# A change to a kernel

A Trainium2 kernel in raw Bass. Each change is traced through the code before it is run; then its result is given, and at the end why.

## The inputs

From the reference program:

~~~python
D_MODEL = 1024
BATCH = 1
SEQ = 512
DEPTH = 2
GRID_W = 64
CTX_LEN = 256
D_MIX = D_MODEL
BRANCH_W = D_MIX // 2
A_HEADS = 8
A_QK = BRANCH_W // (2 * A_HEADS)
A_V = 2 * A_QK
CONV_W = 3
C_HEADS = 8
C_HEAD_DIM = BRANCH_W // C_HEADS
NA_KH = 8
NA_KW = 16
D_GROUPS = 8
D_GROUP_W = BRANCH_W // D_GROUPS
Q_BLOCK = 128
ROPE_BASE = 10000.0
EPS = 1e-6
N_EVEN = (DEPTH + 1) // 2
N_ODD = DEPTH // 2
EVEN_IN = 8 * BRANCH_W
ODD_IN = 6 * BRANCH_W
DEPTH_2 = 1
SSD_HEADS = 8
SSD_HEAD_DIM = 64
SSD_D = SSD_HEADS * SSD_HEAD_DIM
SSD_GROUPS = 2
SSD_STATE = 128
SSD_CONV = 4
SSD_CHUNK = 128
SSD_CONV_DIM = SSD_D + 2 * SSD_GROUPS * SSD_STATE
SSD_COLS = SSD_D + SSD_CONV_DIM + SSD_HEADS
RWKV_HEADS = 8
RWKV_HEAD_DIM = 64
RWKV_D = RWKV_HEADS * RWKV_HEAD_DIM
DECAY_LORA = 64
AAA_LORA = 64
GATE_LORA = 128
RWKV_COLS = 3 * RWKV_D + DECAY_LORA + AAA_LORA + GATE_LORA
RWKV_GN_EPS = 64e-5
D_MIX_2 = SSD_D + RWKV_D
D_IN = SSD_COLS + RWKV_COLS
D_FF = 2816
FFN_CONV = 3
NORM_EPS = 1e-6
def setup_inputs(seed=0):
    out = dict(first_inputs(seed))
    for name, value in second_inputs(seed + 1).items():
        if name != "x":
            out[name + "_2"] = value
    return out
def setup_inputs(seed=0):
    import zlib
    import numpy as np
    out = dict(_drawn_inputs(seed))
    spreads = {}
    factors = {'lam_a': 8.0,
     'rpb_c': 6.343,
     'ssd_conv_b_2': 3.525,
     'ssd_d_2': 3.027,
     'rwkv_w2_2': 8.0,
     'rwkv_a0_2': 4.118,
     'rwkv_k_k_2': 3.667,
     'rwkv_k_a_2': 2.803,
     'rwkv_ln_w_2': 3.634,
     'rwkv_ln_b_2': 8.0,
     'ffn_conv_b_2': 3.793}
    for name, (base, spread) in spreads.items():
        noise = np.random.default_rng([zlib.crc32(name.encode()), seed]).standard_normal(out[name].shape)
        drawn = base * np.exp(spread * noise) if base else spread * noise
        out[name] = __import__('jax').numpy.asarray(drawn.astype(out[name].dtype))
    for name, factor in factors.items():
        out[name] = (out[name] * factor).astype(out[name].dtype)
    return out
~~~

## The kernel

This version passes the check below. Parts that the changes do not touch are left out, as marked.

~~~python
import math
from contextlib import ExitStack
import concourse.bass as bass
import numpy as np
from concourse import mybir
F32 = mybir.dt.float32
F32R = mybir.dt.float32r
ALU = mybir.AluOpType
ACT = mybir.ActivationFunctionType
AX = mybir.AxisListType
P = 128
D = 1024
KD = D // P
S = 512
# ... lines 15 to 19 left out
BW = 512
FT = BW // P
EPS = 1e-6
BANK = 512
A_HEADS = 8
# ... lines 25 to 35 left out
RW_CHUNK = 64
# ... lines 37 to 41 left out
    def __init__(self, eng, sem, base=0):
        self.eng, self.sem, self.base, self.n = eng, sem, base, 0
# ... lines 44 to 50 left out
class Env:
    def at(self, name, shape, dtype, offset):
        return self.nc.alloc_sbuf_tensor_at(name, shape, dtype, offset=offset)
# ... lines 54 to 56 left out
    def chunk_parts(self, name):
        return [self.at(f"{name}_weight_parts{s}", [P, 2, KD, CW], F32R, self.parts_at + s * 8 * KD * CW) for s in range(2)]
# ... lines 59 to 70 left out
def bank(env, b, width=BANK, at=0):
    return env.PS[:, b * BANK + at : b * BANK + at + width]
CW = 256
# ... lines 74 to 76 left out
        self.env, self.prefix, self.offset = env, prefix, offset
# ... lines 78 to 81 left out
class Ring:
    def __init__(self, env, name, source, chunks, parts, ahead=False):
        self.env, self.nc, self.source, self.chunks, self.parts = env, env.nc, source, chunks, parts
        self.hi_done, self.lo_done = env.semaphore(name + "_weights_hi"), env.semaphore(name + "_weights_lo")
# ... lines 86 to 88 left out
        env.raw_count[0] += 16 * ((chunks - 1) // 2)
        env.raw_count[1] += 16 * (chunks // 2 - 1)
# ... lines 91 to 97 left out
    def load_rest(self, sp):
        if self.chunks >= 4:
            with sp.Fori(1, self.chunks // 2) as i:
                for s in range(2):
                    self.load(sp, 2 * i + s, s)
        if self.chunks % 2:
            self.load(sp, self.chunks - 1, 0)
    def prefetch_next(self, sp, following):
        for s in range(2):
            sp.wait_ge(self.lo_done, self.chunks - (self.chunks - 1 - s) % 2)
# ... lines 108 to 120 left out
    def all_lo(self, pool, first=0):
        with pool.Fori(first, self.chunks // 2) as i:
            for s in range(2):
                self.lo(pool, 2 * i + s, s)
        if self.chunks % 2:
            self.lo(pool, self.chunks - 1, 0)
    def transposed(self, s, f, out, tokens, cols=P):
        env = self.env
# ... lines 129 to 137 left out
        env = self.env
# ... lines 139 to 147 left out
def weight_halves(env, name, offsets, order=(0, 1)):
    wide = [env.at(f"{name}_half{i}", [P, 2, KD, BANK], F32R, offset) for i, offset in enumerate(offsets)]
    return wide, [wide[order[c // 2]][:, :, :, c % 2 * CW : (c % 2 + 1) * CW] for c in range(D // CW)]
def split_hi(env, mix, g, t, tok=None):
    tok = env.tok if tok is None else tok
    return env.nc.scalar.copy(tok[:, 0, g * FT : (g + 1) * FT, t * P : (t + 1) * P], mix[g][:, :, t * P : (t + 1) * P])
def split_lo(env, eng, mix, g, t, tok=None):
# ... lines 155 to 158 left out
def stage_out(env, name, streams, mix, ring, wide, next_ring, lead, home_free, junk, first_side=0, split_tiles=1, begun=0):
# ... lines 160 to 165 left out
    sem = lambda n: env.semaphore(f"{name}_{n}")
    mix_hi, mix_lo, product, squared, based, root_ready, gated, added = (
        sem("mix_hi"), sem("mix_lo"), sem("product"), sem("squared"), sem("based"), sem("root"), sem("gated"), sem("added"))
    resquared, reroot, inverse, scaled, turned, affine_done, hi_done, lo_done, step = (
        sem("resquared"), sem("reroot"), sem("inverse"), sem("scaled"), sem("turned"), sem("affine"), sem("hi_done"), sem("lo_done"),
        sem("step"))
# ... lines 172 to 182 left out
    with nc.Block() as block:
        @block.sync
        def _(sp):
            for s in range(2):
                sp.wait_ge(ring.lo_done, ring.chunks - 1 + s)
                sp.dma_start(env.raw[s][:], next_ring.source[s]).then_inc(env.raw_in[s], 16)
        @block.gpsimd
        def _(pool):
            for c in range(2, ring.chunks):
# ... lines 192 to 195 left out
        def _(act):
# ... lines 197 to 199 left out
            def square(i, h):
                if done[i, h] > 1:
                    act.wait_ge(squared, done[i, h] - 1)
                act.wait_ge(product, done[i, h])
# ... lines 204 to 229 left out
            for i in range(0, tiles, 2):
                if i == tiles - 2:
                    for s in range(2):
                        next_ring.hi(act, 0, s, home_free and (product, home_free))
# ... lines 234 to 247 left out
        def _(pe):
            def multiply(i, h, turned_tile=None):
# ... lines 250 to 264 left out
                m.then_inc(product, 1)
# ... lines 266 to 291 left out
        def _(dve):
# ... lines 293 to 325 left out
            for i in range(0, tiles, 2):
# ... lines 327 to 329 left out
                affine(i)
                if i < tiles - 2:
                    lo(i)
                invert(i + 1)
                affine(i + 1)
                if i == tiles - 2:
# ... lines 336 to 342 stand in the diff
        for j in range(4):
            m = env.nc.tensor.matmul(
                env.PS[32 * j : 32 * (j + 1), b * BANK + at : b * BANK + at + MW], cond[:, k, :], slot[:, k, j * MW : (j + 1) * MW],
                start=k == 0, stop=k == KD - 1)
    return m
def mod_columns(env, b, mod_row, chunks):
    halves = env.ident[:].rearrange("p (k x) -> p k x", x=2 * 32)
    for i, n in enumerate(chunks):
        for h in range(2):
            out = env.PS[h * MW : (h + 1) * MW, b * BANK + 4 * i : b * BANK + 4 * (i + 1)].rearrange("p (k r) -> p k r", r=2)
            m = env.nc.tensor.matmul(out, mod_row[:, n * MW : (n + 1) * MW], halves[:, :, 32 * h : 32 * h + 2], start=True, stop=True)
# ... lines 354 to 362 left out
def load_even_head(eng, head, parts, stack, arrived, which=(0, 1)):
    r = head % (P // A_QK)
    rows = slice(r * A_QK, (r + 1) * A_QK)
    for part in which:
        for j, z in ((0, 2 * part), (1, part), (0, 2 * part + 1), (1, part + 2)):
            source = parts[part][j]
            source = source[rows, 0::2, :] if source.shape[1] == FT else source[rows]
            eng.dma_start(stack[head % 2][z * A_QK : (z + 1) * A_QK, j].bitcast(F32), source.bitcast(F32)).then_inc(arrived[head % 2], 16)
def stage_even_mixer(env, ring, out_ring, wide, pT, vN, taps, homes, mix):
    nc, A = env.nc, env.A
    EARLY, TILES = 2 * EVEN_EARLY, 2 * (EVEN_EARLY + EVEN_LATE)
    GROUP = P // A_QK
    UNITS = A_HEADS * NT
    PAIRS, HEAD_PAIRS = UNITS // 2, NT // 2
    LED = 3
    SPLITS = 15, 16, 17, 18
    SQUARES = 40, 42, 44, 49
    with ExitStack() as ctx:
        sem = lambda n: env.semaphore("even_" + n)
        sb = lambda n, shape: ctx.enter_context(nc.sbuf_tensor("mixer_" + n, shape, F32))
        front = Region(env, "front", homes["turned"])
        cond, npre = front("cond", [P, KD, 32]), front("npre", [P, 2, KD, 2])
        lam, lam_t, lam_s, ss = front("lam", [P, 4, A_QK]), front("lam_t", [P, A_QK]), front("lam_s", [P, 2]), front("ss", [P, NT])
        slot_bytes = 4 * KD * CW
        slot_homes = [env.tok_at + s * slot_bytes for s in range(4)] + [env.parts_at + (2 + s) * slot_bytes for s in range(2)]
        slot_homes += [homes["head_hi"], homes["pT"] + 8 * NT * D]
        slots = [nc.alloc_sbuf_tensor_at(f"front_w{n}", [P, KD, CW], F32, offset=at) for n, at in enumerate(slot_homes)]
        flat = pT[:].rearrange("p n t -> p (n t)")
# ... lines 391 to 397 stand in the diff
        tables = env.at("front_tables", [P, 2, S], F32, homes["gate2"])
        swapped = [env.at(f"front_swapped{j}", [P, S], F32, homes["gates"] + 4 * S * j) for j in range(2)]
        exchange = env.at("front_exchange", [P, P], F32, homes["gates"] + 8 * S)
        conv = pT[:, E_Q * FT, :]
        stack = [env.at(f"da_stack{h}", [P, 2, 2, ST], F32R, homes[("x", "gate2")[h]]) for h in range(2)]
        ex_one = env.at("da_exp_one", [P, ST], F32, homes["x"] + 16 * ST)
        ex_zero = [env.at(f"da_exp_zero{b}", [P, ST], F32, homes["gates"] + 4 * ST * b) for b in range(2)]
        atT = [env.at(f"da_turned{b}", [P, ST], F32, homes["turned"] + 4 * ST * b) for b in range(2)]
        head_hi = [env.at(f"da_head_hi{j}", [P, 2, ST], F32R, homes["head_hi"] + 8 * ST * j) for j in range(2)]
        head_lo = [env.at(f"da_head_lo{j}", [P, FT, ST], F32R, homes["pT"] + 4 * (E_Q + j) * FT * ST) for j in range(2)]
        small = Region(env, "da", homes["x"] + 20 * ST)
# ... lines 409 to 411 left out
        head_sq = env.at("da_squares", [P, FT, ST], F32, homes["head_hi"])
        root = env.at("da_root", [P, P], F32, homes["turned"])
        head_mean = env.at("da_head_mean", [P, 64], F32, homes["turned"] + 4 * ST)
# ... lines 415 to 418 left out
        w_in = [sem(f"w_mod_in{n}") for n in range(MOD_FIRST)]
        mod_ready, mod_added, cols_ready, affine = sem("mod_ready"), sem("mod_added"), sem("cols_ready"), sem("affine")
        lam_dot, lam_exp, step = sem("lam_dot"), sem("lam_exp"), sem("step")
        squares, mean_ready, root_ready, inverse_ready, scaled, scaled_c, turned_in, raw_even, raw_odd = (
            sem("squares"), sem("mean"), sem("root"), sem("inverse"), sem("scaled"), sem("scaled_c"), sem("turned_in"), sem("raw_even"),
            sem("raw_odd"))
        normed_x, normed_c_even, normed_c_odd = sem("normed_x"), sem("normed_c_even"), sem("normed_c_odd")
# ... lines 426 to 432 stand in the diff
        stacked, scores_ready = env.even_stacked, [sem(f"scores{m}") for m in range(2)]
        max_ready, exp_done, combined, turned = [sem(f"max{m}") for m in range(2)], [sem(f"exp{m}") for m in range(2)], sem("combined"), sem("turned")
        turned_out, pv_ready, o_out, unit_step = sem("turned_out"), sem("pv"), sem("o_out"), sem("unit_step")
        squared, mean_made, bias_made, o_mean, o_root, inverted, spread_ready, o_normed, mixed_hi, x_back = (
            sem("squared"), sem("mean_made"), sem("bias_made"), sem("o_mean"), sem("o_root"), sem("inverted"), sem("spread"), sem("o_normed"),
            sem("mixed_hi"), sem("x_back"))
# ... lines 439 to 443 left out
        x_bank = lambda n: bank(env, 6 if n >= EARLY else (6, 5)[n % 2])
        c_bank = lambda n: bank(env, 7 if n >= EARLY else (7, 4)[n % 2], L)
        v_bank = lambda n: bank(env, 6 + n % 2, CW)
        vjobs = [(s, t) for s in range(2) for t in range(NT)]
        V_LED = len(vjobs) - LED - 1
# ... lines 449 to 452 left out
        second_parts = lambda part, f: ring.parts[1][:, part, :, f * P : (f + 1) * P]
        job_part = lambda j, part: env.tok[:, part, jobs[j][1], job_cols(j)]
        home = lambda n: (E_Q, E_K, E_G, E_G, E_Z, E_Z, E_G)[n // FT] * FT + n % FT
        product = lambda n: n // FT in (3, 5)
        copies = lambda n: sum(not product(i) for i in range(n))
# ... lines 458 to 464 stand in the diff
        sum_column = lambda hh, qt: hh // 2 * 16 + 2 * qt + hh % 2
        spread_banks, gate_banks = (4, 0, 2, 4), (0, 4, 2)
        score = lambda m, n: env.PS[:, 2 * m * BANK : 2 * m * BANK + n]
        def x_made(eng, n):
            eng.wait_ge(*((tile_ready, n + 1) if n < EARLY else (x_ready, n - EARLY + 1)))
        def c_made(eng, n):
            eng.wait_ge(*((tile_ready, n + 1) if n < EARLY else (c_ready, n - EARLY + 1)))
# ... lines 472 to 474 left out
        with nc.Block() as block:
            @block.sync
            def _(sp):
                def weights(c):
                    sp.dma_start(env.raw[c % 2][:], A["w_in_even"][c]).then_inc(env.raw_in[c % 2], 16)
                def head(h):
                    if h >= 2:
                        sp.wait_ge(scores_ready[1], NT * (h - 1))
                    if h == GROUP:
                        sp.wait_ge(head_lo_done, 8)
                    lo = [head_lo[j][:, h // GROUP :: 2, :] for j in range(2)]
                    load_even_head(sp, h, [[head_hi[j][:] for j in range(2)], lo], stack, stacked)
                sp.dma_start(cond[:], A["cond"]).then_inc(cond_in, 16)
                sp.dma_start(env.X[:], A["x"].rearrange("(t p) d -> p t d", p=P)).then_inc(x_in, 16)
                sp.dma_start(env.CX[:], A["ctx"].rearrange("(t p) d -> p t d", p=P)).then_inc(c_in, 16)
                for n in range(MOD_FIRST):
                    if n == 3:
                        weights(0)
                    sp.dma_start(slots[n][:], A["w_mod"][n]).then_inc(w_in[n], 16)
                weights(1)
                sp.dma_start(tables[:], A["rope"]).then_inc(tables_in, 16)
                sp.dma_start(exchange[:], A["rope_swap"]).then_inc(tables_in, 16)
                sp.wait_ge(scaled, TX)
                sp.wait_ge(scaled_c, TC)
                for c in range(2, EVEN_EARLY + 4):
                    sp.wait_ge(ring.lo_done, c - 1)
# ... lines 501 to 529 stand in the diff
                for g, l in ((2, 1), (0, 0)):
                    sp.dma_start(env.gate[g], A["norm_post"][l].partition_broadcast(P)).then_inc(gates_in, 16)
                sp.dma_start(env.X[:], A["x"].rearrange("(t p) d -> p t d", p=P)).then_inc(x_back, 16)
                sp.dma_start(env.CX[:], A["ctx"].rearrange("(t p) d -> p t d", p=P)).then_inc(x_back, 16)
                out_ring.load_rest(sp)
                sp.wait_ge(x_back, 32)
            @block.gpsimd
            def _(pool):
# ... lines 538 to 548 left out
                for c in range(2, ring.chunks):
# ... lines 550 to 552 left out
                for t in range(EVEN_BEGUN):
# ... lines 554 to 556 left out
            def _(pe):
# ... lines 558 to 633 left out
                def spread(f):
                    if f == 0:
                        pe.wait_ge(inverted, 1)
                    elif f == 1:
                        pe.wait_ge(rows_read, 1)
# ... lines 639 to 647 left out
                def begin_out(i):
# ... lines 649 to 652 left out
                    else:
                        pe.wait_ge(rows_read, 3)
# ... lines 655 to 658 left out
                def gate_row(i):
# ... lines 660 to 664 left out
                    mod_rows(env, gate_banks[i], gate_rows, (4, 0, 0)[i], (0, 1, 0)[i]).then_inc(rows_ready, 1)
                def mod(n):
# ... lines 667 to 669 left out
                    mod_product(env, n % 2, cond, slots[n]).then_inc(mod_ready, 1)
# ... lines 671 to 685 left out
                def token_lo(k, f):
                    pe.wait_ge(lo_x, k + 1)
                    pe.wait_ge(lo_c, k + 1)
                    for out, (a, b) in ((x_bank(f), (0, S)), (c_bank(f), (S, ST))):
                        m = nc.tensor.matmul(
                            out, ring.parts[0][:, 0, k, f * P : (f + 1) * P], env.tok[:, 1, k, a:b], start=False, stop=k == KD - 1)
# ... lines 692 to 701 stand in the diff
                mod(1)
                columns(0)
                mod(2)
                columns(1)
                for j in range(KD):
                    turn_in(j)
# ... lines 708 to 740 left out
                late_mod(0)
                exchanged(0)
                for n in range(2, EARLY):
                    s, f = n // 2 % 2, n % 2
                    if f == 0:
                        pe.wait_ge(ring.lo_done, chunk(n) + 1)
                    if n == 2:
                        pe.wait_ge(first_half_lo, 1)
                    pe.wait_ge(x_out, n - 1)
                    if product(n - 2):
                        pe.wait_ge(c_multiplied, products(n - 1))
# ... lines 752 to 758 stand in the diff
                    if t == 0:
                        pe.wait_ge(ring.lo_done, EVEN_EARLY + s + 1)
# ... lines 761 to 780 stand in the diff
                half = 2 * LED
                for n in range(EARLY, TILES):
                    s, f = n // 2 % 2, n % 2
                    if f == 0:
                        pe.wait_ge(ring.lo_done, chunk(n) + 1)
                    if n == EARLY:
# ... lines 787 to 789 left out
                    for c, out, tokens, ready in ((0, x_bank(n), slice(0, S), x_ready), (1, c_bank(n), slice(S, ST), c_ready)):
                        if c and n == EARLY:
                            pe.wait_ge(v_out, len(vjobs))
                        elif c and product(n - 1):
                            pe.wait_ge(c_multiplied, products(n))
                        elif c:
                            pe.wait_ge(c_copied, copies(n))
                        for k in range(KD):
                            for i, (wp, tp) in enumerate(PASSES):
# ... lines 799 to 803 left out
                                work = (n - EARLY) * (X_WORK + C_WORK) + c * X_WORK + (2 - c) * (3 * k + i + 1)
                                if half < 2 * (UNITS + 2) and half <= issued(work):
# ... lines 806 to 818 left out
                for i in range(EVEN_BEGUN):
                    begin_out(i)
            @block.scalar
            def _(act):
# ... lines 823 to 833 left out
                nc.scalar.activation(cond[:], cond[:], ACT.Silu).then_inc(cond_ready, 1)
# ... lines 835 to 859 left out
                for q in range(KD // 2):
                    act.wait_ge(affine, MOD_FIRST // 2 + 1 + q)
# ... lines 862 to 868 left out
                def copied(n):
# ... lines 870 to 872 left out
                    nc.scalar.copy(pT[:, home(n), S:ST], c_bank(n)).then_inc(c_copied, 1)
# ... lines 874 to 876 left out
                def head_split(n, late):
                    j, m = divmod(n, 2)
                    nc.scalar.activation(
                        head_hi[j][:, m, :], pT[:, (E_Q + j) * FT + 2 * m + late, :], ACT.Copy, scale=(A_QK**-0.5, 1.0)[j]).then_inc(head_hi_done, 1)
# ... lines 881 to 926 left out
                for n in range(EARLY):
                    if not product(n):
                        copied(n)
                    if n == 3 * FT - 1:
                        act.wait_ge(x_out, n + 1)
                        act.wait_ge(c_copied, copies(n + 1))
                        gated(0, FT)
# ... lines 934 to 940 stand in the diff
                            head_split(i, 0)
                nc.scalar.activation(warm[:], env.eps[:], ACT.Exp)
                ring.hi(act, EVEN_EARLY // 2 + 1, 0, (v_ready, NT))
                for u in range(LED):
                    unit_steps(u)
                ring.hi(act, EVEN_EARLY // 2 + 1, 1, (v_ready, 2 * NT))
                for u in range(LED, UNITS + 2):
# ... lines 948 to 953 left out
                            act.wait_ge(stacked[1], 16 * 8 * 2)
                        head_split(SPLITS.index(u), 1)
                    for n in range(EARLY, TILES):
                        if u == c_after(n):
                            if not product(n):
                                copied(n)
# ... lines 960 to 966 stand in the diff
                            if f:
                                act.wait_ge(conv_step, 5 * f)
                            else:
                                act.wait_ge(stacked[1], 16 * 8 * 2)
                                act.wait_ge(stacked[0], 16 * 8 * 2)
# ... lines 972 to 978 left out
                act.wait_ge(x_ready, TILES - EARLY)
                for t in range(EVEN_BEGUN):
                    split_hi(env, mix, 1, t, env.out_tok).then_inc(mixed_hi, 1)
                for n, a in ((TILES - 2, 0), (TILES - 1, FT - 1)):
# ... lines 983 to 985 left out
                    act.wait_ge(c_copied, copies(n + 1))
                    gated(a, FT - 1 if a == 0 else FT)
            @block.vector
            def _(dve):
# ... lines 990 to 994 left out
                def affines(l, b, done):
                    cols = bank(env, b, 4 * MOD_FIRST).rearrange("p (j k r) -> p j k r", j=2, k=KD)
# ... lines 997 to 1001 left out
                def affine_part(n):
# ... lines 1003 to 1005 left out
                    if n < MOD_FIRST // 2:
# ... lines 1007 to 1065 left out
                for q in range(KD // 2):
                    dve.wait_ge(affine, MOD_FIRST // 2 + 1 + q)
# ... lines 1068 to 1079 left out
                def late_sum(n):
                    dve.wait_ge(late_ready, n + 1)
                    added(MOD_FIRST + n, n % 2).then_inc(late_added, 1)
# ... lines 1083 to 1089 left out
                def x_evacuated(n):
# ... lines 1091 to 1094 left out
                    if product(n):
# ... lines 1096 to 1098 left out
                def c_evacuated(n):
                    tile = pT[:, home(n), S:ST]
                    c_made(dve, n)
                    if n // FT == 5:
                        dve.wait_ge(c_copied, copies(n - FT + 1))
                    nc.vector.tensor_tensor(tile, c_bank(n), tile, ALU.mult).then_inc(c_multiplied, 1)
# ... lines 1105 to 1120 left out
                def head_rest(n, late):
                    j, m = divmod(n, 2)
                    dve.wait_ge(head_hi_done, n + 1 + 4 * late)
                    nc.vector.scalar_tensor_tensor(
                        head_lo[j][:, 2 * m + late, :], pT[:, (E_Q + j) * FT + 2 * m + late, :], (A_QK**-0.5, 1.0)[j], head_hi[j][:, m, :].bitcast(F32),
# ... lines 1126 to 1142 left out
                def gate_row(i):
                    g, source = ((2, 2), (1, 0), (0, 0))[i]
                    dve.wait_ge(gates_in, 16 * 2)
                    dve.wait_ge(rows_ready, 3 if i else 1)
                    rows = env.PS[:, gate_banks[i] * BANK : (gate_banks[i] + 2) * BANK]
                    nc.vector.tensor_tensor(env.gate[g], rows, env.gate[source], ALU.mult).then_inc(rows_read, 1)
                def unit_steps(u):
                    if u < UNITS:
                        maximum(u, 0)
                    if 1 <= u <= UNITS:
                        combine(u - 1)
                    if u < UNITS:
                        maximum(u, 1)
                for n in range(EARLY):
# ... lines 1157 to 1176 stand in the diff
                for u in range(LED, UNITS + 1):
                    unit_steps(u)
                    if u - 1 in SPLITS:
                        head_rest(SPLITS.index(u - 1), 1)
                    for n in range(EARLY, TILES):
                        if u == x_after(n):
                            x_evacuated(n)
                        if u == c_after(n) and product(n):
                            c_evacuated(n)
                        for piece in range(3):
                            if u == c_after(n) + 2 + piece and n // FT == 5:
# ... lines 1188 to 1217 left out
def layer_even(env):
    nc, A = env.nc, env.A
    with ExitStack() as layer:
# ... lines 1221 to 1224 left out
        ring = Ring(env, "even", A["w_in_even"], 8 * BW // CW, env.operands("even", ST), ahead=True)
        homes = dict(env.even_homes, pT=pT_at, head_hi=nc.sbuf_base)
        sb(layer, "head_hi_home", [P, 4 * ST])
        homes["turned"] = nc.sbuf_base
        sb(layer, "turned_home", [P, 2 * ST])
        taps = sb(layer, "taps", [P, FT, 3])
        wide, chunks = weight_halves(env, "out0", (env.parts_at, pT_at + E_Q * group), (1, 0))
        out_ring = Ring(env, "out0", A["w_out"][0], D // CW, chunks, ahead=True)
        env.out_tok = env.at("out0_token_parts", [P, 2, KD, ST], F32R, env.tok_at)
        mix = [pT[:, g * FT : (g + 1) * FT, :] for g in (E_G, E_Z)]
        stage_even_mixer(env, ring, out_ring, wide, pT, vN, taps, homes, mix)
        env.tok = env.out_tok
        env.ring = Ring(env, "odd", A["w_in_odd"], sum(ODD_CHUNKS) + 4, env.chunk_parts("odd"), ahead=True)
        norm = lambda r: (env.gain[:, 1, :, r], env.shift[:, 1, :, r])
        stage_out(
            env, "out0", [(env.X, TX, 0, env.gate[0], *norm(0)), (env.CX, TC, TX, env.gate[1], *norm(1))],
            mix, out_ring, wide, env.ring, (1, S), 2 * NT - 2, pT[:, E_O * FT : (E_O + 1) * FT, :].rearrange("p f t -> p (f t)"), 1,
            EVEN_BEGUN, EVEN_BEGUN)
O_Q, O_GN, O_GD = range(3)
ODD_CHUNKS = 6, 2
def stage_odd_proj(env, ring, pT, kT, vN, uN, tables):
    nc = env.nc
    ONLY_X, KEYS = ODD_CHUNKS
    with ExitStack() as ctx:
        sem = lambda name: env.semaphore("odd_" + name)
# ... lines 1250 to 1254 left out
        with nc.Block() as block:
# ... lines 1256 to 1266 left out
            def _(pe):
# ... lines 1268 to 1285 left out
                for n, (c, _, t) in enumerate(jobs):
# ... lines 1287 to 1292 left out
                    ring.natural(c % 2, t, bank(env, n % 4, CW)).then_inc(n_ready, 1)
# ... lines 1294 to 1304 left out
            def _(dve):
# ... lines 1306 to 1313 left out
                for n, (c, dst, t) in enumerate(jobs):
                    dve.wait_ge(n_ready, n + 1)
                    nc.vector.tensor_copy(dst[:, t, (c % 2) * CW : (c % 2 + 1) * CW], bank(env, n % 4, CW)).then_inc(n_out, 1)
# ... lines 1317 to 1328 left out
    nc, A = env.nc, env.A
    q_parts, k_parts = parts
    with ExitStack() as ctx:
        sem = lambda name: env.semaphore("ff_" + name)
        token_ready, token_out, feat_ready, mixed, gated, scaled = (
            sem("token"), sem("token_out"), sem("feature"), sem("mixed"), sem("gated"), sem("scaled"))
        hi_done, lo_done = sem("hi_done"), sem("lo_done")
# ... lines 1336 to 1396 left out
def stage_neighbourhood(env, pT, kT, vN, parts, stacks, bias, scored, ring, mix):
    nc, A = env.nc, env.A
# ... lines 1399 to 1401 left out
    with ExitStack() as ctx:
        sem = lambda name: env.semaphore("na_" + name)
# ... lines 1404 to 1417 left out
        with nc.Block() as block:
            @block.sync
            def _(sp):
                sp.wait_ge(ring.lo_done, 2)
                for p in range(1, HALF_HEADS):
                    if p >= 2:
                        sp.wait_ge(scores_ready, 2 * TX * (p - 1))
                    for head in (2 * p, 2 * p + 1):
                        load_keys(sp, head, p, parts[1], stacks[p % 2][1], arrived(p))
                        load_queries(sp, head, p, parts[0], stacks[p % 2][0], arrived(p))
# ... lines 1428 to 1436 left out
            def _(pe):
# ... lines 1438 to 1459 left out
                def weigh(n):
# ... lines 1461 to 1464 left out
                    for j in range(NT):
                        for h in range(2):
                            head = head_of(2 * n + h)
                            r = nc.tensor.matmul(
                                env.PS[h * C_HD : (h + 1) * C_HD, at : at + P], vN[:, j, head * C_HD : (head + 1) * C_HD],
# ... lines 1470 to 1560 left out
def layer_odd(env):
    nc, A = env.nc, env.A
    with ExitStack() as layer:
# ... lines 1564 to 1584 left out
        wide, chunks = weight_halves(env, "out1", (weights_at, kT_at))
        ring = Ring(env, "out1", A["w_out"][1], D // CW, chunks, ahead=True)
# ... lines 1587 to 1592 left out
        env.ring = Ring(env, "sec", A["w_in_2"], sum(SECOND_CHUNKS), env.chunk_parts("sec2"), ahead=True)
# ... lines 1594 to 1604 left out
def stage_second(env, ring, pT, mix, pT_at, rest_at, early, dt_consts, loads):
    nc, A, C2 = env.nc, env.A, env.C2
    order = [T_LO, T_GL, *range(T_K, T_K + FT), *range(T_R, T_R + FT), *range(T_V, T_V + FT)]
    CONV, Z = 8, 2 * TX
    with ExitStack() as ctx:
        sem = lambda name: env.semaphore("sec_" + name)
# ... lines 1611 to 1642 left out
        with nc.Block() as block:
            @block.sync
            def _(sp):
# ... lines 1646 to 1651 left out
                for c in range(3, ring.chunks):
# ... lines 1653 to 1657 left out
            def _(pool):
# ... lines 1659 to 1666 left out
                for c in range(2, ring.chunks):
# ... lines 1668 to 1671 left out
            def _(pe):
# ... lines 1673 to 1768 left out
                for n in range(Z):
# ... lines 1770 to 1773 left out
                    ring.natural(c % 2, n % TX, bank(env, spot(CONV + n), CW)).then_inc(z_ready, 1)
# ... lines 1775 to 1780 left out
            def _(act):
# ... lines 1782 to 1791 left out
                def silu(n):
                    h, t = n // TX, n % TX
                    act.wait_ge(z_ready, n + 1)
                    nc.scalar.activation(
                        mix[:, 2 * h : 2 * h + 2, tok(t)], bank(env, spot(CONV + n), CW).rearrange("p (f x) -> p f x", x=P), ACT.Silu).then_inc(z_out, 1)
# ... lines 1797 to 1849 left out
                for r in range(RW_TILES):
                    c = 8 + r // 2
                    if r % 2 and c < ring.chunks:
# ... lines 1853 to 1970 left out
def head_sums(env, out, src, f):
    nc, C2 = env.nc, env.C2
    for j in range(TX):
        m = nc.tensor.matmul(
            out[32 * j : 32 * (j + 1), :], C2["head"][:, f, :], src[:, j * P : (j + 1) * P], start=f == 0, stop=f == FT - 1)
# ... lines 1976 to 1983 left out
    banks = env.PS[:, first_bank * BANK : (first_bank + TX) * BANK].rearrange("p (j x) -> p j x", x=BANK)
# ... lines 1985 to 1987 left out
def stage_rwkv_features(env, pT, W, G, quarter):
    nc, C2 = env.nc, env.C2
    with ExitStack() as ctx:
        sem = lambda name: env.semaphore("rwf_" + name)
# ... lines 1992 to 2007 left out
        chunks = lambda x: x.rearrange("p f (c j) -> p (f c) j", j=RW_CHUNK)
        ends = lambda: W["end"][:].rearrange("p f c -> p (f c)").unsqueeze(2).to_broadcast([P, FT * CHUNKS, RW_CHUNK])
        with nc.Block() as block:
# ... lines 2011 to 2092 left out
            def _(dve):
# ... lines 2094 to 2121 left out
                nc.vector.tensor_scalar(chunks(k)[:, :, 0:1], chunks(kkn)[:, :, 0:1], -1.0, None, ALU.mult).then_inc(a_ready, 1)
                dve.wait_ge(step, st.n)
                dve.wait_ge(b_ready, 1)
                nc.vector.tensor_tensor(chunks(ended_b), chunks(bT), ends(), ALU.mult).then_inc(ended, 1)
                nc.vector.tensor_tensor(kT, kT, inv, ALU.mult).then_inc(k_ready, 1)
                dve.wait_ge(k_ready, 1)
                nc.vector.tensor_tensor(chunks(ended_k), chunks(kT), ends(), ALU.mult).then_inc(ended, 1)
# ... lines 2129 to 2155 left out
def stage_out_rest(env, x, gate, gain, mix, ring, wide, next_ring, junk):
    nc = env.nc
    sem = lambda n: env.semaphore(f"out2_{n}")
    mix_hi, mix_lo, product, squared, based, root_ready, gated, added = (
        sem("mix_hi"), sem("mix_lo"), sem("product"), sem("squared"), sem("based"), sem("root"), sem("gated"), sem("added"))
    resquared, reroot, inverse, scaled, turned, affine_done, hi_done, lo_done, step = (
        sem("resquared"), sem("reroot"), sem("inverse"), sem("scaled"), sem("turned"), sem("affine"), sem("hi_done"), sem("lo_done"),
        sem("step"))
# ... lines 2164 to 2171 left out
    with nc.Block() as block:
        @block.sync
        def _(sp):
            for s in range(2):
                sp.wait_ge(ring.lo_done, ring.chunks - 1 + s)
                sp.dma_start(env.raw[s][:], next_ring.source[s]).then_inc(env.raw_in[s], 16)
        @block.gpsimd
        def _(pool):
            pool.wait_ge(mix_lo, TX)
            for c in range(2, ring.chunks):
# ... lines 2182 to 2185 left out
        def _(act):
            def square(i, h):
# ... lines 2188 to 2190 left out
                act.wait_ge(product, n)
# ... lines 2192 to 2213 left out
            for s in range(2):
                next_ring.hi(act, 0, s, (product, TX))
# ... lines 2216 to 2226 left out
        def _(pe):
# ... lines 2228 to 2232 left out
            for i in range(TX):
# ... lines 2234 to 2238 left out
                m.then_inc(product, 1)
            pe.wait_ge(ring.lo_done, ring.chunks)
            for i in range(TX):
# ... lines 2242 to 2247 left out
                m.then_inc(product, 1)
# ... lines 2249 to 2313 left out
def stage_rwkv_core(env, pT, W, G, mixed, y, ring, wide):
    nc, C2 = env.nc, env.C2
    PAIRS = 2 * TX
    with ExitStack() as ctx:
        sem = lambda name: env.semaphore("rwc_" + name)
        product, masked = sem("product"), sem("masked")
# ... lines 2320 to 2348 left out
        with nc.Block() as block:
            @block.tensor
            def _(pe):
                for p in range(PAIRS):
# ... lines 2353 to 2364 left out
                    m.then_inc(product, 1)
# ... lines 2366 to 2478 left out
            def _(pool):
                ends = W["end"][:].rearrange("p f c -> p (f c)").unsqueeze(2).to_broadcast([P, FT * CHUNKS, HD])
                diagonal = pT[:, T_K : T_K + FT, :].rearrange("p f (c l) -> p (f c) l", l=HD)
                pool.wait_ge(product, PAIRS)
# ... lines 2483 to 2533 left out
            def _(dve):
                for p in range(PAIRS):
                    t, q = p // 2, p % 2
                    dve.wait_ge(product, p + 1)
# ... lines 2538 to 2588 left out
def stage_rwkv_post(env, pT, W, G, y, mixed, ring, wide):
    nc, C2 = env.nc, env.C2
    old = env.retired(ring)
    with ExitStack() as ctx:
        sem = lambda name: env.semaphore("rwp_" + name)
# ... lines 2594 to 2596 left out
        with nc.Block() as block:
            @block.tensor
            def _(pe):
                for j in range(TX):
                    if j == TX - 1:
                        pe.wait_ge(squared, 1)
                    for f in range(FT):
                        m = nc.tensor.matmul(
                            bank(env, 0, P)[32 * j : 32 * (j + 1), :], C2["head"][:, f, :], squares_of(G)[:, f, j * P : (j + 1) * P],
# ... lines 2606 to 2651 left out
def stage_ffn_up(env, ring, down_ring, fT, yb, taps, conv_b):
    nc, A = env.nc, env.A
    with ExitStack() as ctx:
        sem = lambda name: env.semaphore("ffu_" + name)
        ready, based, conv_done, gated, product_done, hi_done, lo_done, step = (
            sem("ready"), sem("based"), sem("conv"), sem("gated"), sem("product"), sem("f_hi"), sem("f_lo"), sem("step"))
# ... lines 2658 to 2740 left out
def down_tile(env, ring, fT, c, t, by_half=False):
# ... lines 2742 to 2752 left out
    nc, A = env.nc, env.A
    with ExitStack() as ctx:
        sem = lambda name: env.semaphore("ffd_" + name)
# ... lines 2756 to 2835 left out
SHAPES2 = {
    "upto": [P, P], "ones": [P, P], "centre": [P, P], "reset": [P, S], "masks": [P, 5, HD], "level": [P, LEVELS, HD], "eye": [P, HD],
    "head": [P, FT, 32], "spread": [P, FT, P],
# ... lines 2839 to 2842 left out
def layer_second(env):
    nc, A = env.nc, env.A
    with ExitStack() as block2:
        top = nc.sbuf_base
        with ExitStack() as mixers:
# ... lines 2848 to 2858 left out
            EARLY, DT = ("mu", "ssd_taps", "ssd_conv_b"), ("a_log", "upto", "dt_bias", "ones")
            loads = const(["ssd_d", "ssd_norm"]) + const(n for n in env.C2 if n not in EARLY + DT + ("ssd_d", "ssd_norm"))
            loads += [(taps[:], A["ffn_taps"]), (conv_b[:], A["ffn_conv_b"])]
            loads += [(post_mix[:], A["post_mix"].partition_broadcast(P)), (post_ffn[:], A["post_ffn"].partition_broadcast(P))]
            stage_second(env, env.ring, pT, mix, pT_at, mix_at + 4 * FT * S, const(EARLY), const(DT), loads)
            region = Region(env, "rw", env.tok_at)
            G, g = region("chunks", [P, 9, TX, BW]), region("g", [P, FT, S])
# ... lines 2866 to 2870 left out
            wide, chunks = weight_halves(env, "out2", (env.tok_at + 8 * KD * S, pT_at))
            ring = Ring(env, "out2", A["w_out_2"], D // CW, chunks, ahead=True)
# ... lines 2873 to 2880 left out
        down = A["ffn_down"].rearrange("c p r n -> c p (r n)").rearrange("c p (k n) -> c p k n", n=CW)
# ... lines 2882 to 2884 left out
def build_program(nc, A, out):
    env = Env()
    env.nc, env.A = nc, A
    env.stage_semaphores = []
    with ExitStack() as ctx:
        sb = lambda name, shape: ctx.enter_context(nc.sbuf_tensor(name, shape, F32))
        env.PS = ctx.enter_context(nc.psum_tensor("banks", [P, 8 * BANK], F32))
        x_at = -(-nc.sbuf_base // 32) * 32
        env.X = sb("resid_x", [P, TX, D])
        env.ident = sb("identity", [P, P])
        env.gain = sb("gain", [P, 2, KD, 2])
        env.shift = sb("shift", [P, 2, KD, 2])
        env.neg_lam = sb("neg_lam", [P, 1])
        env.subln = sb("subln_col", [P, 1])
        env.eps = sb("eps", [P, 1])
        env.pre2, env.pre_ffn = sb("pre_mix", [P, KD]), sb("pre_ffn", [P, KD])
        env.raw_at = nc.sbuf_base
        env.raw = [sb(f"weight_chunk{s}", [P, KD, CW]) for s in range(2)]
        env.raw_in = [ctx.enter_context(nc.semaphore(f"weight_chunk_in{s}")) for s in range(2)]
        env.raw_count = [0, 0]
        env.even_stacked = [ctx.enter_context(nc.semaphore(f"even_stacked{s}")) for s in range(2)]
        env.bias_in = ctx.enter_context(nc.semaphore("na_bias_in"))
        env.odd_stacked = [ctx.enter_context(nc.semaphore(f"odd_stacked{s}")) for s in range(2)]
        env.tok_at = nc.sbuf_base
        sb("operand_home", [P, 2 * KD * ST + 4 * KD * CW])
        env.parts_at = env.tok_at + 8 * KD * ST
# ... lines 2911 to 2922 left out
        env.store = store
# ... lines 2924 to 2928 left out
def chunked(w, width=CW):
    K, N = w.shape
    return np.ascontiguousarray(w.reshape(K // P, P, N // width, width).transpose(2, 1, 0, 3))
# ... lines 2932 to 2948 left out
    at = 2 * np.pi * (np.outer(t, t) % S) / S
# ... lines 2950 to 2963 left out
    both = np.concatenate([laid[:, :, 1 : BIAS_SLOTS + 1], laid[:, :, 0:BIAS_SLOTS]])
    return np.ascontiguousarray(both.reshape(P, C_HEADS, BIAS_SLOTS * GRID_W))
def second_constants():
# ... lines 2967 to 2971 left out
    c = {
# ... lines 2973 to 2975 left out
        "head": owner[:, :, None] == h, "spread": (p % 32)[:, None, None] == owner.T[None],
    }
    return {k: np.ascontiguousarray(v, np.float32) for k, v in c.items()}
def second_arrays(I):
# ... lines 2980 to 2983 left out
    a["w_in_2"] = chunked(np.concatenate([xbc, z, w_lo, a_lo, g_lo, k, r, v], 1))
    a["w_dt"] = chunked(dt, SSD_HEADS)[0]
# ... lines 2986 to 2998 left out
    a["w_out_2"] = chunked(I["w_out_2"][0])[[2, 3, 0, 1]]
# ... lines 3000 to 3002 left out
    a["ffn_up"] = chunked(up)
# ... lines 3004 to 3007 left out
def host_arrays(I):
    a = {}
    a["x"], a["ctx"] = I["x"][0], I["ctx"][0]
    cond = np.zeros((P, KD, 32), np.float32)
    cond[:, :, 0:2] = np.stack([I["c"][0], I["c_ctx"]], -1).reshape(KD, P, 2).transpose(1, 0, 2)
    a["cond"] = cond
    a["w_mod"] = np.concatenate([chunked(I["w_mod"][l]) for l in range(2)])
# ... lines 3015 to 3018 left out
    a["norm_post"] = I["norm_post"]
    a["lam_a"] = I["lam_a"][0]
    a["ident"] = np.eye(P, dtype=np.float32)
    a["subln"] = np.ascontiguousarray(np.tile(I["subln_a"][0], 2)[:, None])
    halves = lambda branches: [2 * b + h for b in branches for h in range(BW // CW)]
# ... lines 3024 to 3030 stand in the diff
    a["w_in_odd"] = chunked(I["w_in_odd"][0])[halves([0, 3, 5, 1, 2, 4])]
    a["dft_t"], a["dft_f"] = dft_constants()
    a |= second_arrays(I)
    a["na_bias"] = window_bias(I["rpb_c"][0])
    return a
# ... lines 3036 to 3041 left out
    A = {k[3:]: nc.dram_tensor(k, v.shape, mybir.dt.from_np(v.dtype), kind="ExternalInput").ap() for k, v in arrays.items()}
# ... lines 3043 to 3046 left out
~~~

## The check

Each version is built for the chip and then run in the instruction-level simulator with its race detector on. The run must end, and the outputs must be finite and agree with the reference within bounds. A version can fail by a data race, a semaphore race, a deadlock, NaN or inf, wrong values, a read of memory that it has not written, or a refusal by the build. The simulator fills memory that was never written with NaN and refuses most reads of bytes that still belong to an earlier tile.

## Change 1, to the kernel above

~~~diff
--- before.py
+++ after.py
@@ -336,7 +336,7 @@
                     lo(i)
                 lo(i + 1)
 E_Z, E_G, E_O, E_Q, E_K = range(5)
-EVEN_EARLY, EVEN_LATE, EVEN_BEGUN = 8, 6, 2
+EVEN_EARLY, EVEN_LATE, EVEN_BEGUN = 6, 8, 2
 MOD_FIRST, MOD_LATE, MW = 8, 16, CW // 4
 def mod_product(env, b, cond, slot, at=0):
     for k in range(KD):
@@ -391,7 +391,8 @@
         xs = flat[:, 0 : NT * D].rearrange("p (t d) -> p t d", d=D)
         turned_x = flat[:, NT * D : 2 * NT * D].rearrange("p (k t) -> p k t", t=ST)
         xs_turned = flat[:, 0 : NT * D].rearrange("p (k t) -> p k t", t=ST)
-        late = env.at("front_late", [P, KD, CW], F32, homes["x"])
+        late = [env.at(f"front_late{s}", [P, KD, CW], F32, homes["x"] + s * slot_bytes) for s in range(2)]
+        lates = lambda n: range(max(2 * n - 3, 0), min(2 * n - 1, MOD_LATE))
         v_flat = vN[:].rearrange("p t c -> p (t c)")
         mod_row, bmod = v_flat[:, 0 : 24 * MW], v_flat[:, 24 * MW : 48 * MW]
         gate_rows = env.at("front_gate_rows", [P, 8 * MW], F32, homes["gates"] + 8 * ST)
@@ -426,7 +427,7 @@
         hi_done, lo_x, lo_c, first_half_hi, first_half_lo = (
             sem("hi_done"), sem("lo_x"), sem("lo_c"), sem("first_half_hi"), sem("first_half_lo"))
         late_in, late_ready, late_added, late_cols, late_affine, rows_ready, rows_read = (
-            sem("late_in"), sem("late_ready"), sem("late_added"), sem("late_cols"), sem("late_affine"), sem("rows_ready"), sem("rows_read"))
+            [sem(f"late_in{s}") for s in range(2)], sem("late_ready"), sem("late_added"), sem("late_cols"), sem("late_affine"), sem("rows_ready"), sem("rows_read"))
         tile_ready, x_out, c_copied, c_multiplied, silu_done, v_ready, v_out = (
             sem("tile_ready"), sem("x_out"), sem("c_copied"), sem("c_multiplied"), sem("silu_done"), sem("v_ready"), sem("v_out"))
         x_ready, c_ready = sem("x_ready"), sem("c_ready")
@@ -458,7 +459,7 @@
         products = lambda n: sum(product(i) for i in range(n))
         chunk = lambda n: n // 2 + (2 if n >= EARLY else 0)
         X_WORK, C_WORK = 6 * KD, 3 * KD
-        issued = lambda work: 2 * LED - 1 + work * 2 // 17
+        issued = lambda work: 2 * LED - 1 + work * 2 // 23
         x_after = lambda n: (issued((n - EARLY) * (X_WORK + C_WORK) + X_WORK) - 1) // 2
         c_after = lambda n: (issued((n - EARLY + 1) * (X_WORK + C_WORK)) - 1) // 2
         T0, O0 = 4 * BANK, 5 * BANK + L
@@ -501,29 +502,21 @@
                     if c == 3:
                         sp.wait_ge(first_half_lo, 1)
                     weights(c)
-                    for p in (2 * c - 4, 2 * c - 3):
-                        if p < MOD_LATE:
-                            if p:
-                                sp.wait_ge(late_ready, p)
-                            sp.dma_start(late[:], A["w_mod"][MOD_FIRST + p]).then_inc(late_in, 16)
+                    for p in range(4 * (c - 2), min(4 * (c - 1), MOD_LATE)):
+                        if p >= 2:
+                            sp.wait_ge(late_ready, p - 1)
+                        sp.dma_start(late[p % 2][:], A["w_mod"][MOD_FIRST + p]).then_inc(late_in[p % 2], 16)
                 sp.wait_ge(late_ready, MOD_LATE)
                 sp.wait_ge(head_lo_done, 4)
                 sp.wait_ge(rope_done, 2 * FT)
                 head(0)
                 head(1)
-                for c in (12, 13):
+                for c in range(EVEN_EARLY + 4, ring.chunks):
                     sp.wait_ge(ring.lo_done, c - 1)
                     weights(c)
-                head(2)
-                head(3)
-                sp.wait_ge(ring.lo_done, 13)
-                weights(14)
-                head(4)
-                head(5)
-                sp.wait_ge(ring.lo_done, 14)
-                weights(15)
-                head(6)
-                head(7)
+                    if c >= EVEN_EARLY + 5:
+                        head(c - EVEN_EARLY - 3)
+                head(A_HEADS - 1)
                 ring.prefetch_next(sp, out_ring)
                 sp.wait_ge(combined, UNITS)
                 sp.wait_ge(turned, UNITS)
@@ -692,10 +685,10 @@
                     if k == KD - 1:
                         m.then_inc(tile_ready, 1)
                 def late_mod(n):
-                    pe.wait_ge(late_in, 16 * (n + 1))
+                    pe.wait_ge(late_in[n % 2], 16 * (n // 2 + 1))
                     if n >= 2:
                         pe.wait_ge(late_added, n - 1)
-                    mod_product(env, n % 2, cond, late).then_inc(late_ready, 1)
+                    mod_product(env, n % 2, cond, late[n % 2]).then_inc(late_ready, 1)
                 pe.wait_ge(cond_ready, 1)
                 pe.wait_ge(small_in, SMALL)
                 mod(0)
@@ -752,7 +745,8 @@
                     else:
                         pe.wait_ge(c_copied, copies(n - 1))
                     ring.transposed(s, f, (x_bank(n), c_bank(n)), ((0, S), (S, ST))).then_inc(tile_ready, 1)
-                    late_mod(n - 1)
+                    for p in lates(n):
+                        late_mod(p)
                     if n <= 2 * FT:
                         exchanged(n - 1)
                 for n, (s, t) in enumerate(vjobs):
@@ -761,20 +755,18 @@
                     if n == 0:
                         pe.wait_ge(x_out, EARLY - 1)
                     elif n == 1:
-                        pe.wait_ge(c_multiplied, products(EARLY - 1))
+                        pe.wait_ge(c_copied, copies(EARLY - 1))
                     else:
                         pe.wait_ge(v_out, n - 1)
                     ring.natural(s, t, v_bank(n)).then_inc(v_ready, 1)
                     if n == 0:
-                        late_mod(MOD_LATE - 1)
-                    if n == 1:
                         pe.wait_ge(late_added, MOD_LATE)
                         pe.wait_ge(rope_done, 2 * FT)
                         mod_columns(env, 2, mod_row, range(12, 20)).then_inc(late_cols, 1)
                     if n == V_LED:
                         pe.wait_ge(late_affine, 2)
                         pe.wait_ge(x_out, EARLY)
-                        pe.wait_ge(c_multiplied, products(EARLY))
+                        pe.wait_ge(c_copied, copies(EARLY))
                     if V_LED <= n < V_LED + LED:
                         for h in (2 * (n - V_LED), 2 * (n - V_LED) + 1):
                             half_step(h)
@@ -934,7 +926,7 @@
                     if n % 2:
                         c = n // 2 + 2
                         ring.hi(act, c // 2, c % 2, (tile_ready, n + 1))
-                    if n == EARLY - 3:
+                    if n == EARLY - 2:
                         act.wait_ge(rope_done, 2 * FT)
                         act.wait_ge(c_copied, 2 * FT)
                         for i in range(4):
@@ -960,7 +952,7 @@
                             if n % 2 and chunk(n) + 2 < ring.chunks:
                                 c = chunk(n) + 2
                                 ring.hi(act, c // 2, c % 2, (c_ready, n - EARLY + 1))
-                        if u == c_after(n) + 1 and product(n):
+                        if u == c_after(n) + 1 and n // FT == 5:
                             f = n % FT
                             act.wait_ge(c_multiplied, products(n + 1))
                             act.wait_ge(x_out, n + 1)
@@ -1157,20 +1149,18 @@
                     x_evacuated(n)
                     if product(n):
                         c_evacuated(n)
-                    if n:
-                        late_sum(n - 1)
+                    for p in lates(n) if n else ():
+                        late_sum(p)
                     if 2 <= n < 2 * FT + 2:
                         roped(n - 2)
                     if n >= EARLY - 2:
                         for i in (2 * (n - EARLY + 2), 2 * (n - EARLY + 2) + 1):
                             head_rest(i, 0)
                 for n, (s, t) in enumerate(vjobs):
-                    if n == 2:
+                    if n == 1:
                         dve.wait_ge(late_cols, 1)
                         affines(1, 2, late_affine)
                     dve.wait_ge(v_ready, n + 1)
-                    if n == 0:
-                        late_sum(MOD_LATE - 1)
                     nc.vector.tensor_copy(vN[:, t, s * CW : (s + 1) * CW], v_bank(n)).then_inc(v_out, 1)
                     if V_LED <= n < V_LED + LED:
                         unit_steps(n - V_LED)
@@ -3024,7 +3014,7 @@
     w = I["w_in_even"][0].copy()
     maps = w[:, 0 : 2 * BW].reshape(D, 2, A_HEADS * A_QK // P, P // A_QK, 2, A_QK)
     w[:, 0 : 2 * BW] = maps.transpose(0, 1, 4, 2, 3, 5).reshape(D, 2 * BW)
-    a["w_in_even"] = chunked(w)[halves([0, 1, 7, 4, 2, 6, 5, 3])]
+    a["w_in_even"] = chunked(w)[halves([0, 1, 7, 2, 4, 6, 5, 3])]
     a["rope"], a["rope_swap"] = rope_constants()
     a["conv_b"] = np.ascontiguousarray(I["conv_b"][0].reshape(3, FT, P).transpose(2, 1, 0))
     a["w_out"] = np.stack([chunked(I["w_out"][0])[[2, 3, 0, 1]], chunked(I["w_out"][1])])
~~~

### Trace

1. Hunks in order.
- `EVEN_EARLY, EVEN_LATE` become 6, 8. EARLY is 12 instead of 16; TILES stays 28.
- `late` becomes two [P, KD, CW] buffers at `homes["x"]` + 0 and + 8192. `lates(n)` is new.
- `late_in` becomes two semaphores.
- `issued` divides by 23.
- SP: late loads are four per chunk; later weights and heads are in one loop.
- PE `late_mod` uses `late[n % 2]`; the early loop runs `lates(n)`.
- PE v jobs: `c_copied` waits replace `c_multiplied`; `mod_columns` (bank 2) moves to n == 0.
- ACT: head splits at n == 10; conv block only for `n // FT == 5`.
- DVE: `late_sum` follows `lates`; `affines` moves to n == 1.
- Host: branches 2 and 4 swap.

2. Do the columns still match their jobs? Early chunks 0..5 are branches 0, 1, 7 (homes Q, K, G). Chunks 6 and 7 are branch 2, the v jobs. `chunk(n)` for n >= 12 is n // 2 + 2, so tiles 12..15 use chunks 8 and 9, branch 4, home E_G with `product` true. Then come 6, 5, 3 as before. The host order agrees with the code.

3. Does `lates` cover 0..15 once? n=1: 0; n=2: 1, 2; n=5: 7, 8; n=8: 13, 14; n=9: 15; n=10: `range(17, 16)`, empty. PE runs `late_mod(0)` by hand and starts at n=2; DVE takes 0 at n=1. Both make 16.

4. Is a late slot overwritten too early? The load of p waits `late_ready, p - 1`, which says mod p-2, the last reader of that slot, is complete. `late_in[n % 2]` must reach 16*(n//2+1): p=4 needs 48 on semaphore 0, from loads 0, 2, 4. Load 4 is issued only after mod 2, which itself waited for load 2, so two loads in flight never share a semaphore. PSUM bank n % 2 is guarded by `late_added, n - 1`. Closed.

5. Can SP and PE block each other early? c=2: weights(2), loads 0 and 1 free, 2 after mod 0, 3 after mod 1. Mod 1 runs at PE n=2, needing chunk 1 and `first_half_lo`. c=3: `lo_done` 2, weights(3), loads 4..7; load 7 waits `late_ready` 6, mod 5 at n=4, which needs chunk 2, already issued. c=4 issues weights(4), then load 8 (for PE n=5). c=5 issues weights(5) before loads 12..15; load 15 waits mod 13 at n=8, which needs chunk 4. Weights(6) follows before the v jobs. On DVE, sums 1 and 2 at n=2 feed mods 3 and 4 at n=3. No cycle.

6. Who else uses the bytes of `late`? Together they span 16384 bytes, the size of `resid_x` (4 * 1024 * 4); the definition of `homes["x"]` is left out. SP issues the loads after `scaled, TX`. `stack[0]` is 12288 bytes, `ex_one` follows, and `small` starts at 20*ST = 15360, overlapping the last 1024 bytes of `late[1]`. `head(0)` waits `late_ready, MOD_LATE`. DVE unit work starts at v job 8, after all sums. ACT's `warm` comes after `copied(11)`, whose tile matmuls follow mod 15 on PE; the Trainium skill's TensorE page says matmuls complete in program order. The contents of `small` are left out, so an earlier writer there cannot be excluded or shown.

7. v-job banks. Tile 10 has banks 6 and 7, tile 11 has 5 and 4. Job 0 (bank 6) waits `x_out` 11; job 1 (bank 7) waits `c_copied` copies(11) = 11, which includes tile 10. Before units at job 8, PE waits `x_out` 12 and `c_copied` 12, freeing banks 5 and 4. With no early product, the replaced waits are the needed ones.

8. `mod_row` lives in vN: 24*64 floats. `mod_columns` reads chunks 12..19, floats 768..1279. Copy 0 writes 0..255, copy 1 writes 512..767, copy 2 writes 1024..1279. DVE waits `late_cols` before copy 1, so the first overlapping copy is ordered. PE waits `late_added` 16 and `rope_done` 8 at job 0; DVE reaches both at n=9 without a v job. Bias rows from 1536 are first overwritten at job 3, after all sums. Gate-row copies are in left-out lines.

9. Head splits. ACT at n=10 waits `rope_done` 8; `roped(7)` runs at DVE n=9, before the `head_rest` at n=10 that waits for ACT. All four splits are done there, so DVE n=11 gets 2 and 3. ACT's `gated(0, FT)` at n=11 waits `x_out` 12, issued by DVE right after n=10. No cycle.

10. Late pacing. Chunk 8 and 9 hi parts come from `EVEN_EARLY // 2 + 1` = 4, freed by `v_ready`. Total work is 16*72 = 1152, so `issued` ends at 5+100 = 105, beyond the 100 halves. Unseen code after the loops handles the last tiles. Old tile 26: x at u=47, c at 48; tile 27: 51, 52. New tile 26: 1056*2//23 = 91, 96 gives 47; 1080 gives 98 and 48. Tile 27: 103 gives 51; 105 gives 52. The same tiles fall after the loops.

11. SP heads against weights. NT is 6. c=11 then head(2) (scores 6), c=12 then head(3) (scores 12), c=13 then head(4) (scores 18, `head_lo_done` 8), c=14, head(5); c=15, head(6), head(7).
- Chunk 10 hi is at ACT u = c_after(13) = 8, so head(3) is ready before ACT's split wait at u=15.
- Chunk 11 hi is at u=14, so weights(13) and head(4) need u about 19, before unit 24.
- Chunk 12 hi is at u=20: head(5) before unit 30.
- Chunk 13 hi is at u=27: head(6) before 36; head(7) before 42.
PE needs chunk 14 at tile 24, near u=39; it is issued near u=20. Closed.

12. Group 3 now runs late. DVE's line `u == c_after(n) and product(n)` evacuates c; the PE waits use `products(n)`. The ACT conv block would otherwise fire for tiles 12..15, and the new test `n // FT == 5` excludes them. ACT's copy of G is ordered: PE waited `c_copied` 12 before units, and `c_made` follows PE. `silu_done` waits are in left-out lines of `x_evacuated`.

13. Does the tighter conv spacing hang? c_after of 20..23 is 30, 33, 36, 39. The ACT block for 21 is at u=34 and waits `conv_step, 5`; DVE's last piece for tile 20 is at 30+4 = 34. DVE `unit_steps(34)` calls `combine(33)`, so it needs exps only up to unit 33, and those come in ACT's earlier trips. Tile 21's `c_multiplied` was made at u=33. The last pieces end at u=43. The conv buffer is tile 0 of E_Q, read only by heads 0..3, and `stacked` 256 covers that. Tile 24 overwrites G tile 0 at u=41, after tile 20's pieces at 34.

14. Nothing printed fails. The riskiest access is the second late buffer over the X home. It is closed against `stack[0]` by `sp.wait_ge(late_ready, MOD_LATE)` and against early X readers by `sp.wait_ge(scaled, TX)`. What remains is in left-out users of `small`, the gate-row copies and `silu_done`. The forecast is a pass.

Verdict before the run: it passes the check (chance of passing: 80 in 100).

### Result

The version passed the check. It also gave the right result on a Trainium2 chip.

## Why change 1 passed

A near version failed with a data race:

~~~text
PsumBankConflict: PSUM bank conflict (core 0): PE WRITE(banks) and the earlier Activation READ(banks) both use PSUM bank 7, partitions 0-31, and nothing orders them: the earlier instruction is Activation instruction #66 and engine PE is only synchronized with Activation instructions through #65.
Prior Instruction I-4213 : ACT TensorCopy wait:S[even_tile_ready]>=11 out=[dt.float32@even_pT_set+5120:[[15360, 128], [1, 256]]] in=[dt.float32@banks_set+3584:[[4096, 128], [1, 256]]]  update:S[even_c_copied]++1
[cut]
~~~

From that version to this one:

~~~diff
--- before.py
+++ after.py
@@ -756,5 +756,5 @@
                         pe.wait_ge(x_out, EARLY - 1)
                     elif n == 1:
-                        pe.wait_ge(c_multiplied, products(EARLY - 1))
+                        pe.wait_ge(c_copied, copies(EARLY - 1))
                     else:
                         pe.wait_ge(v_out, n - 1)
@@ -767,5 +767,5 @@
                         pe.wait_ge(late_affine, 2)
                         pe.wait_ge(x_out, EARLY)
-                        pe.wait_ge(c_multiplied, products(EARLY))
+                        pe.wait_ge(c_copied, copies(EARLY))
                     if V_LED <= n < V_LED + LED:
                         for h in (2 * (n - V_LED), 2 * (n - V_LED) + 1):
~~~

The weakest place is the handover of PSUM bank 7 from the early tiles to the v jobs. With EARLY = 12, tile 10 uses `c_bank(10)`, bank 7, and v job 1 writes `v_bank(1)`, also bank 7. No tile below 12 is a `product`, so the Activation engine's `copied(n)` is what empties its context bank. The passing line is `pe.wait_ge(c_copied, copies(EARLY - 1))`: copies(11) = 11, the increment made by `copied(10)`.

The near version waited `c_multiplied, products(EARLY - 1)`. That is products(11) = 0, met at once. Its message names Activation instruction #66, a read of bank 7 that waits `even_tile_ready` >= 11 and increments `even_c_copied`: `copied(10)`. PE was synchronized only through #65. The message does not print the PE write; v job 1 is likely.

In the kernel before the change, EARLY was 16 and tiles 12 to 15 were products, so `c_multiplied` was the right counter there. The second changed wait had the same empty count, products(12) = 0, for tile 11 in bank 4; the message names no fault there.

The rule comes from the message, and the Trainium skill's page on PSUM agrees: engines must be ordered by bank and quadrant.

The trace in hindsight. The forecast was right. Step 7 decided it: it gave tile 10 banks 6 and 7, counted copies(11) = 11, and saw that with no early product the replaced waits are the needed ones, which is the near version's fault exactly. Steps 6, 8 and 12 rested partly on left-out lines: the home of X and the users of `small`, the gate-row copies, and the `silu_done` waits. Step 10 leaned on unseen code after the loops. The simulator pass settles those doubts for the checker's run, and the chip run gave the right result.

To carry over. When a change moves which tiles fall before a PSUM bank handover, evaluate each guarding count at the new boundary and check that it covers the access that now empties the bank; a count that becomes 0 guards nothing.
